# A change to a kernel

A Trainium2 kernel in raw Bass. Each change is traced through the code before it is run; then its result is given, and at the end why.

## The inputs

From the reference program:

~~~python
D_MODEL = 1024
BATCH = 1
SEQ = 128
DEPTH = 1
DEC_BATCH = 1
DEC_SEQ = 512
PAST_LEN = 128
GRID_W = 64
POOL_WIDTH = 512
POOL_GROUPS = 4
POOL_GROUP_DIM = POOL_WIDTH // POOL_GROUPS
POOL_WINDOWS = (2, 4, 8, 16)
N_RET_HEADS = 4
RET_DK = 128
RET_DV = 256
RET_QK_WIDTH = N_RET_HEADS * RET_DK
RET_V_WIDTH = N_RET_HEADS * RET_DV
IN_WIDTH = POOL_WIDTH + 2 * RET_QK_WIDTH + 2 * RET_V_WIDTH
RET_CHUNK = 128
N_BRANCHES = 2
N_EXPERTS = 16
EXPERT_FF = 2816
EC_CAPACITY_FACTOR = 2
ROPE_BASE = 10000.0
EPS = 1e-6
kernel_name = "hybrid_pool_retention_ec_moe_diffusion_step"
_drawn_inputs = setup_inputs
def setup_inputs(seed: int = 0) -> dict:
    key = jax.random.key(seed)
    ks = jax.random.split(key, 26)
    f32 = jnp.float32
    nrm = lambda k, shape, s: jax.random.normal(k, shape, f32) * s
    gamma0 = 1.0 - 2.0 ** (-5.0 - np.arange(N_RET_HEADS, dtype=np.float32))
    decay_init = jnp.asarray(np.log(-np.log(gamma0)).astype(np.float32))
    return {
        "x_prompt": nrm(ks[0], (BATCH, SEQ, D_MODEL), 1.0),
        "x_sample": nrm(ks[1], (DEC_BATCH, DEC_SEQ, D_MODEL), 1.0),
        "c": nrm(ks[2], (DEC_BATCH, D_MODEL), 1.0),
        "state_ret": nrm(ks[3], (DEC_BATCH, DEPTH, 2, N_RET_HEADS, RET_DK, RET_DV), 1.0),
        "c_ctx": nrm(ks[4], (D_MODEL,), 1.0),
        "w_ada": nrm(ks[5], (DEPTH, D_MODEL, 6 * D_MODEL), 0.5 * D_MODEL ** -0.5),
        "b_ada": nrm(ks[6], (DEPTH, 6 * D_MODEL), 0.02),
        "norm1_g": 1.0 + nrm(ks[7], (DEPTH, D_MODEL), 0.02),
        "w_in": nrm(ks[8], (DEPTH, D_MODEL, IN_WIDTH), D_MODEL ** -0.5),
        "w_pool": nrm(ks[9], (DEPTH, POOL_GROUPS, POOL_GROUP_DIM, POOL_GROUP_DIM), POOL_GROUP_DIM ** -0.5),
        "pool_scale": 1.0 + nrm(ks[10], (DEPTH, POOL_WIDTH), 0.02),
        "w_pool_out": nrm(ks[11], (DEPTH, POOL_WIDTH, D_MODEL), POOL_WIDTH ** -0.5),
        "ret_decay": decay_init[None, None, :] + nrm(ks[12], (DEPTH, 2, N_RET_HEADS), 0.05),
        "ret_gn_g": 1.0 + nrm(ks[13], (DEPTH, RET_V_WIDTH), 0.02),
        "w_ret_out": nrm(ks[14], (DEPTH, RET_V_WIDTH, D_MODEL), RET_V_WIDTH ** -0.5),
        "w_branch_gate": nrm(ks[15], (DEPTH, D_MODEL, N_BRANCHES * D_MODEL), D_MODEL ** -0.5),
        "b_branch_gate": nrm(ks[16], (DEPTH, N_BRANCHES * D_MODEL), 0.02),
        "w_out": nrm(ks[17], (DEPTH, D_MODEL, D_MODEL), D_MODEL ** -0.5),
        "norm2_g": 1.0 + nrm(ks[18], (DEPTH, D_MODEL), 0.02),
        "w_router": nrm(ks[19], (DEPTH, D_MODEL, N_EXPERTS), D_MODEL ** -0.5),
        "w_exp_gate": nrm(ks[20], (DEPTH, N_EXPERTS, D_MODEL, EXPERT_FF), D_MODEL ** -0.5),
        "w_exp_up": nrm(ks[21], (DEPTH, N_EXPERTS, D_MODEL, EXPERT_FF), D_MODEL ** -0.5),
        "w_exp_down": nrm(ks[22], (DEPTH, N_EXPERTS, EXPERT_FF, D_MODEL), EXPERT_FF ** -0.5),
        "final_norm_g": 1.0 + nrm(ks[23], (D_MODEL,), 0.02),
    }
def setup_inputs(seed=0):
    import zlib
    import numpy as np
    out = dict(_drawn_inputs(seed))
    spreads = {}
    factors = {'pool_scale': 8.0,
     'ret_gn_g': 8.0,
     'b_branch_gate': 8.0,
     'norm2_g': 8.0,
     'final_norm_g': 2.907}
    for name, (base, spread) in spreads.items():
        noise = np.random.default_rng([zlib.crc32(name.encode()), seed]).standard_normal(out[name].shape)
        drawn = base * np.exp(spread * noise) if base else spread * noise
        out[name] = __import__('jax').numpy.asarray(drawn.astype(out[name].dtype))
    for name, factor in factors.items():
        out[name] = (out[name] * factor).astype(out[name].dtype)
    return out
~~~

## The kernel

This version passes the check below. Parts that the changes do not touch are left out, as marked.

~~~python
import numpy as np
import concourse.bass as bass
from concourse import mybir
from contextlib import ExitStack
F32 = mybir.dt.float32
F32R = mybir.dt.float32r
I32 = mybir.dt.int32
U32 = mybir.dt.uint32
ALU = mybir.AluOpType
ACT = mybir.ActivationFunctionType
AX = mybir.AxisListType
P = 128
D = 1024
KT = D // P
L_S, L_P = 512, 128
NS = L_S // P
NT = NS + 1
T = L_S + L_P
# ... lines 19 to 24 left out
NE = 16
FF = 2816
C_S, C_P = 2 * L_S // NE, 2 * L_P // NE
# ... lines 28 to 41 left out
FH = FF // 2
Q = P // 4
NX = 3
FC = FH // 4
# ... lines 46 to 52 stand in the diff
UP_BANK = (5, 6, 7)
FN = FC // 2
STEP = (("g", 0), ("d", 0), ("g", 1), ("d", 1), ("g", 2), ("d", 2), ("d", 3), ("g", 3), ("u", 0), ("u", 1), ("u", 2), ("u", 3))
POS = {piece: t for t, piece in enumerate(STEP)}
# ... lines 57 to 61 left out
AHEAD = 6
SPARE_END = L_P + Q - C_P
# ... lines 64 to 132 left out
    for kind in ("q", "k"):
# ... lines 134 to 157 left out
    for kind in ("q", "k"):
# ... lines 159 to 164 left out
    for lt in ORDER:
# ... lines 166 to 173 left out
class Plan:
    def __init__(self, units, banks):
        self.at = {u: i for i, (u, _) in enumerate(units)}
# ... lines 177 to 179 left out
    def bank(self, u):
# ... lines 181 to 199 left out
def build(nc, x_prompt, x_sample, c, state_ret, c_ctx, w_ada, b_ada, norm1_g, w_in, w_pool, pool_scale,
# ... lines 201 to 203 left out
    with ctx:
        base = 16512
        def at(name, offset, shape, dt=F32):
            return nc.alloc_sbuf_tensor_at(name, shape, dt, offset=base + offset)
        A, X, CC, RT, HT, M0 = 0, 45056, 65536, 116736, 141312, 174080
# ... lines 209 to 258 left out
        small = misc("small", [P, 64])
        wr_sb = misc("wr_sb", [P, KT, NE])
        wp_sb = misc("wp_sb", [P, 4, P])
        dead = place[0]
# ... lines 263 to 284 left out
        ring = [at(f"ring{i}", o, [P, PIECE]) for i, o in enumerate(
# ... lines 286 to 302 left out
        top_v = at("top_v", dead + 30816, [NE, NX * Q])
        top_i = at("top_i", dead + 31200, [NE, CAP], U32)
        top_f = at("top_f", dead + 31584, [NE, NX * Q])
        x_g, xs_t = at("x_g", dead, [P, NX, DC]), at("xs_t", dead + 3072, [P, NX, KT * Q])
# ... lines 307 to 328 stand in the diff
        gate_p = at("gate_p", dead + 30496, [P, FTH, Q // 2])
        low, high, minus_high = kpow[:, 4:5], kpow[:, 5:6], kpow[:, 6:7]
        def unit(u):
            both = xu_a[:, :, 2 * u:2 * u + 2, :] if u < 8 else xu_b[:, :, 2 * u - 16:2 * u - 14, :]
# ... lines 333 to 335 left out
        bank = [ctx.enter_context(nc.psum_tensor(f"bank{i}", [P, 512], F32)) for i in range(8)]
        ada_ps = bank[7]
        h2_dram = nc.dram_tensor("h2_scratch", (T + Q - C_P, D), F32, kind="Internal").ap()
        acc_dram = nc.dram_tensor("acc_scratch", (T + Q - C_P, D), F32, kind="Internal").ap()
        h2_rows, acc_rows, ys_rows, yp_rows = (
            d.rearrange("t (c w) -> (t c) w", c=4) for d in (h2_dram, acc_dram, y_sample[0], y_prompt[0]))
        ada_dram = nc.dram_tensor("ada_scratch", (96, P), F32, kind="Internal").ap()
        def sem(name):
            return ctx.enter_context(nc.semaphore(name))
# ... lines 345 to 354 left out
        s_x2, s_fg = sem("s_x2done"), sem("s_fg")
        s_ms, s_sqrt, s_rstd, s_xn = sem("s_ms"), sem("s_sqrt"), sem("s_rstd"), sem("s_xn")
# ... lines 357 to 364 left out
        s_state, s_outst, s_stdma = sem("s_state"), sem("s_outst"), sem("s_stdma")
        s_mv, s_osq, s_on = sem("s_mv"), sem("s_osq"), sem("s_on")
# ... lines 367 to 373 stand in the diff
        s_mixfree = sem("s_mixfree")
        dve_step, act_step = sem("dve_step"), sem("act_step")
        s_sh2, s_lg = sem("s_sh2"), sem("s_lg")
        wo_full, wo_read = sem("wo_full"), sem("wo_read")
        s_h2, s_h2w, s_acc = sem("s_h2"), [sem(f"s_h2w{i}") for i in range(NT)], sem("s_acc")
        s_rmax, s_rexp, s_aff = sem("s_rmax"), sem("s_rexp"), sem("s_aff")
# ... lines 380 to 385 stand in the diff
        s_up2, s_upt, x_dve, x_act, s_xn2 = (sem(n) for n in ("s_up2", "s_upt", "x_dve", "x_act", "s_xn2"))
        s_hold = sem("s_hold")
        s_topp, s_xp, s_gath0 = sem("s_topp"), sem("s_xp"), sem("s_gath0")
# ... lines 389 to 394 stand in the diff
            r0 = SPARE_END + lt * P if lt < NS else 0
            return slice(r0, r0 + P)
# ... lines 397 to 414 left out
        def landed(n):
# ... lines 416 to 419 left out
        def load_vectors(eng, first, last):
            row = 0
            for i, v in enumerate((c[0], c_ctx, norm1_g[0], norm2_g[0], ret_gn_g[0], pool_scale[0],
                                   b_branch_gate[0], b_ada[0])):
                n = v.shape[0] // P
                if first <= i < last:
                    dst, landed = (cond_rows[row:row + n, :], s_cond) if i < 2 else (vec_rows[row - 16:row - 16 + n, :], s_vec)
# ... lines 427 to 430 left out
        def _(sp):
# ... lines 432 to 465 left out
            def gate_up(s, slot, up, i, e, half, ahead):
                sp.wait_ge(e_used, s + 1)
                src = (w_exp_gate, w_exp_up)[up][0, ahead:NE][expert_at(e)].rearrange("a (p k) f -> p (a k) f", k=KT)\
                    [:, 2 * i:2 * i + 2, (1 - half) * FH:(2 - half) * FH]
                sp.dma_start(ring[slot][:, 0:2 * FH].rearrange("p (k f) -> p k f", f=FH), src).then_inc(e_landed[slot], 16)
            def down(s, slot, i, e, half):
                sp.wait_ge(e_used, s + 1)
                src = w_exp_down[0, expert_at(e), (1 - half) * FH:(2 - half) * FH, :].rearrange("a (p f) d -> p (a f d)", f=FTH)\
                    [:, DOWN_AT[i] * D:(DOWN_AT[i] + DOWN_N[i]) * D]
                sp.dma_start(ring[slot][:, 0:DOWN_N[i] * D], src).then_inc(e_landed[slot], 16)
            def step(s, e, half, e_down):
                for t in range(RING):
                    slot = (FIRST + t) % RING
                    if half and t == EARLY - FIRST:
                        for lt in range(NT):
                            sp.wait_ge(s_h2w[lt], 16)
                    kind, i = STEP[t]
                    if kind == "d":
                        down(s + t, slot, i, e_down, 1 - half)
# ... lines 485 to 502 stand in the diff
        def _(pool):
# ... lines 504 to 517 left out
            ):
                pool.dma_start(dst, src).then_inc(s_const, 16)
# ... lines 520 to 618 left out
            for d in (h2_dram, acc_dram):
                pool.dma_start(d[L_P:SPARE_END, :], x_prompt[0, 0:Q - C_P, :]).then_inc(s_spare, 16)
# ... lines 621 to 627 left out
                pool.dma_start(x2[:, lt, :], x_dram(lt)).then_inc(s_x2in[lt], 16)
# ... lines 629 to 645 stand in the diff
            for cnd in range(2):
                for q in range(4):
                    pool.dma_start(g2_q[q * Q:(q + 1) * Q, cnd, :].rearrange("p (j q) -> p j q", j=2),
                                   ada_row(5, cnd)[:, 2 * q:2 * q + 2, :].to_broadcast([Q, 2, P])).then_inc(s_g2, 16)
# ... lines 650 to 661 stand in the diff
            hold()
            def expert(e):
# ... lines 664 to 668 left out
                pool.wait_ge(e_rows, NX * e + NX)
# ... lines 670 to 674 left out
            pool.wait_ge(e_comb, STEPS)
            pool.dma_start(fg_b[:], final_norm_g.rearrange("(a n) -> a n", a=1).to_broadcast([P, D])).then_inc(s_fg, 16)
            for q in range(4):
# ... lines 678 to 692 stand in the diff
            src = tr(("t", kind, lt))
            dst = (q_t if kind == "q" else k_t)[:, :, lt * P:(lt + 1) * P]
            nc.scalar.activation(dst, src[:, :].rearrange("p (a b) -> p a b", a=H), ACT.Copy).then_inc(tr_read["act"], 1)
        def on_t(h, u, tr):
            n = 2 if u < 2 else 1
            src = tr(("on", h, u))[:, 0:n * DV].rearrange("p (t a b) -> p a t b", t=n, a=2)
            dst = o_t[:, 2 * h:2 * h + 2, 2 * u * P:(2 * u + n) * P].rearrange("p a (t b) -> p a t b", t=n)
            nc.scalar.activation(dst, src, ACT.Copy).then_inc(tr_read["act"], 1)
        @block.scalar
        def _(act):
            steps = [0]
            def tick(ins):
                steps[0] += 1
                ins.then_inc(act_step, 1)
                act.wait_ge(act_step, steps[0])
            load_vectors(act, 0, 8)
            def split(nth):
# ... lines 710 to 712 left out
                act.wait_ge(*landed(INDEX[b]))
# ... lines 714 to 857 left out
            for b in MAIN:
# ... lines 859 to 866 left out
                for cc in range(4 if kind == "po" else 2):
                    for f in range(2):
# ... lines 869 to 890 left out
                        elif kind in ("sr", "sp"):
# ... lines 892 to 895 left out
                            dst, b0 = (mix, 8) if kind == "sr" else (sig_p, 0)
# ... lines 897 to 953 left out
            def evictions(r):
# ... lines 955 to 966 left out
                for c in range(4):
                    rows = slice(c * Q, c * Q + Q // 2)
                    nc.scalar.activation(silu_g[rows, 2, :], bank[1][rows, 0:FC], ACT.Copy).then_inc(e_evict, 1)
# ... lines 970 to 974 left out
            def up_copy(r):
                act.wait_ge(e_used, RING * r + RING + FIRST + RING)
                nc.scalar.activation(silu_g[:, 2, :], bank[UP_BANK[2]][:, 0:FC], ACT.Copy).then_inc(s_up2, 1)
            def even_step(e):
# ... lines 979 to 985 left out
                for j in range(2):
                    ins = nc.scalar.activation(xs_t[:, 2, :].rearrange("p (k t) -> p k t", t=Q)[:, :, j * Q // 2:(j + 1) * Q // 2],
                                               half, ACT.Copy)
                ins.then_inc(e_xt, 2)
            def odd_step(e):
# ... lines 991 to 1000 stand in the diff
                even_step(e)
                odd_step(e)
            evictions(STEPS - 2)
            silu(STEPS - 2)
# ... lines 1005 to 1024 stand in the diff
            def tick(ins):
                steps[0] += 1
                ins.then_inc(dve_step, 1)
                dve.wait_ge(dve_step, steps[0])
# ... lines 1029 to 1131 left out
            def rotate(s):
                kind, lt = "qk"[s // NT], s % NT
                dve.wait_ge(acc_read["act"], ACT_READ[kind, lt])
                if kind == "q":
                    if lt >= 2:
                        dve.wait_ge(tr_full, TR.full(("t", "q", lt - 2)))
                    dst = q_rope[:, lt % 2, :]
                else:
                    dst = k_n[:, lt, :]
# ... lines 1141 to 1198 left out
            def moments(h, u):
                tiles = range(2 * u, min(2 * u + 2, NT))
# ... lines 1201 to 1205 left out
                for lt in tiles:
                    done = s_mv
                    if u < 2:
                        steps[0] += 1
                        done = dve_step
# ... lines 1211 to 1325 left out
            def softmax(group, lo, n):
# ... lines 1327 to 1332 left out
                dve.wait_ge(s_rexp, group + 1)
                tick(nc.vector.reduce_sum(a, rows, AX.X))
                tick(nc.vector.reciprocal(b, a))
                nc.vector.tensor_tensor(rows, rows, b.unsqueeze(2).to_broadcast([P, n, NE]), ALU.mult).then_inc(s_aff, 1)
            def top_k(group, cap, c0):
                dve.wait_ge(tr_read["act"], TR_ACT["af", group, 0])
# ... lines 1339 to 1352 left out
            residual(2)
            second_norm(2)
            softmax(0, NS, 1)
            residual(3)
            second_norm(3)
            top_k(1, C_P, C_S)
            dve.wait_ge(s_top, C_P // 8)
            tick(nc.vector.tensor_copy(top_f[:, C_S:CAP], top_i[:, C_S:CAP]))
            own = ident[0:NE, NE - 1:NE]
            nc.vector.tensor_scalar(top_v[:, CAP:], top_v[:, C_S:CAP], own, None, ALU.mult)
            nc.vector.scalar_tensor_tensor(out=top_f[:, CAP:], in0=top_f[:, C_S:CAP], scalar=own,
                                           in1=edge[0:NE, 4, :], op0=ALU.mult, op1=ALU.add).then_inc(s_topp, 1)
# ... lines 1365 to 1370 stand in the diff
                nc.vector.tensor_copy(gate_all[:, :, x0:x1].rearrange("p e x -> p x e"), src).then_inc(gate_out, 1)
            def transpose_rows(x, dst=xs_t):
                return nc.vector.transpose(dst[:, x, :].rearrange("p (k t) -> p k t", k=KT),
                                           x_g[:, x, :].rearrange("p (r k) -> p k r", k=KT))
# ... lines 1375 to 1381 stand in the diff
            softmax(1, 0, NS)
            top_k(0, C_S, 0)
            dve.wait_ge(s_top, CAP // 8)
            nc.vector.tensor_copy(top_f[:, 0:C_S], top_i[:, 0:C_S]).then_inc(s_top, 1)
            lists(0, 0, 2, e_idx, s_idx)
# ... lines 1387 to 1393 stand in the diff
                ins.then_inc(s_xn2, 1)
# ... lines 1395 to 1404 left out
            def piece_sums(r, i, first, last):
                slot = (FIRST + POS["g", i]) % RING
                dve.wait_ge(e_landed[slot], 16 * r + (16 if slot >= FIRST else 32))
                w = ring[slot][:, 0:2 * FH].rearrange("p (k c n f) -> p k c n f", k=2, c=4, n=2)
                for j in range(first, last):
                    k, n, kk, nn, sign = SUMS[j]
                    nc.vector.tensor_tensor(sums[:, (N_SUM * i + j) % SUM_SLOTS], w[:, k, :, n, :], w[:, kk, :, nn, :],
                                            ALU.add if sign > 0 else ALU.subtract).then_inc(sums_done, 1)
            def gate_done(r, i):
                dve.wait_ge(e_used, RING * r + RING + FIRST + POS["g", i] + 1)
# ... lines 1415 to 1425 left out
            def combine(r):
# ... lines 1427 to 1453 left out
                nc.vector.tensor_tensor(gate_p[:], turned[:, :, 0:Q // 2], turned[:, :, Q // 2:], ALU.add).then_inc(e_comb, 1)
            def hidden(r, out):
                for x in range(2):
# ... lines 1457 to 1459 left out
                    nc.vector.tensor_tensor(hid[:, x, :], silu_g[:, x, :], bank[UP_BANK[x]][:, 0:FC], ALU.mult).then_inc(e_mul, 1)
                for x in range(2):
                    dve.wait_ge(e_mul, 2 * r + x + 4)
                    nc.vector.transpose(out[:, :, x * Q:(x + 1) * Q],
                                        hid[:, x, :].rearrange("p (r f) -> p f r", f=FTH)).then_inc(e_hid, 1)
# ... lines 1465 to 1469 left out
                nc.vector.tensor_tensor(out[:, :, 2 * Q:].rearrange("p f (j t) -> p f j t", j=2),
                                        turned.rearrange("p f (j t) -> p f j t", j=2),
# ... lines 1472 to 1478 stand in the diff
            tick(nc.vector.tensor_tensor(first, part[0], part[1], ALU.add))
            tick(nc.vector.tensor_tensor(first, first, part[2], ALU.add))
            tick(nc.vector.tensor_tensor(first, first, part[3], ALU.add))
# ... lines 1482 to 1486 left out
            dve.wait_ge(s_acc, 16 * NT)
# ... lines 1488 to 1490 left out
            def products(i):
                for x in range(NX):
                    dve.wait_ge(e_silu if x < 2 else e_comb, x % 2 + 1)
                    nc.vector.tensor_tensor(hid[:, x, :], silu_g[:, x, :], bank[UP_BANK[x]][:, 0:FC], ALU.mult).then_inc(e_mul, 1)
            def hidden_transpose(i, out):
                for x in range(NX):
                    dve.wait_ge(e_mul, NX * i + x + 1)
                    nc.vector.transpose(out[:, :, x * Q:(x + 1) * Q],
                                        hid[:, x, :].rearrange("p (r f) -> p f r", f=FTH)).then_inc(e_hid, 1)
            def scaled(dst, x):
                return nc.vector.scalar_tensor_tensor(
# ... lines 1502 to 1508 stand in the diff
                    scaled(out_rows[:, x, :], x).then_inc(e_out, 1)
            def rows_second(e):
                nc.vector.tensor_copy(idx_scatter[:].unsqueeze(1), idx_all[:, expert_at(e), :]).then_inc(e_idx, 1)
                for x in range(NX):
                    scaled(hid[:, x, 0:DC], x).then_inc(e_out, 1)
                for x in range(NX):
                    dve.wait_ge(e_out, 2 * NX * e + NX + x + 1)
                    nc.vector.tensor_tensor(out_rows[:, x, :], out_rows[:, x, :], hid[:, x, 0:DC], ALU.add).then_inc(e_rows, 1)
            def down_done(r):
                dve.wait_ge(e_used, RING * r + RING + FIRST + POS["d", 3] + 1)
            def even_step(e):
                nc.vector.tensor_copy(idx_gather[:].unsqueeze(1), idx_all[:, expert_at(e + 1), :]).then_inc(e_idx, 1)
# ... lines 1521 to 1529 left out
            def odd_step(e):
# ... lines 1531 to 1533 left out
                dve.wait_ge(e_rows, NX * e + NX)
                combine(2 * e + 1)
# ... lines 1536 to 1545 stand in the diff
            products(0)
            hidden_transpose(0, hid_t)
            with dve.Fori(0, NE - 1) as e:
                even_step(e)
                odd_step(e)
            done = 2 * NX * (NE - 1)
            step_sums(STEPS - 2)
            down_done(STEPS - 2)
# ... lines 1554 to 1581 stand in the diff
            def acc(u):
# ... lines 1583 to 1594 left out
            def ada(b):
                n = INDEX["ada", b]
                pe.wait_ge(*landed(n))
# ... lines 1598 to 1867 left out
            def router(i):
                lt = ORDER[i]
                pe.wait_ge(tr_read["act"], TR_READ_H2[lt])
                for k in range(KT):
                    ins = mm(bank[LG_BANK[lt]][:, lt * NE:(lt + 1) * NE], h2_t[:, i % 2, k * P:(k + 1) * P], wr_sb[:, k, :],
                             start=k == 0, stop=k == KT - 1)
                    if i == 3 and k == 0:
                        ins.then_inc(e_used, EARLY - 3)
                ins.then_inc(s_lg, 1)
            def aff_transpose(group, tiles):
                pe.wait_ge(s_aff, 2 - group)
                o = tr(("af", group, 0))
                for lt in tiles:
                    ins = transpose(o[0:NE, (lt % NS) * P:(lt % NS + 1) * P], aff[:, lt, :])
                    if lt == 0:
                        ins.then_inc(e_used, RING - EARLY)
                ins.then_inc(tr_full, 1)
            def spread(unit, top, tiles):
                o = tr(unit)
                for x in tiles:
                    for c in range(4):
# ... lines 1889 to 1901 stand in the diff
                pe.wait_ge(w_lo_done, NTH["wo", j])
                for i in range(2):
                    if j == 0:
                        wo_banks(i)
                    for kk in range(2):
                        if i == 0:
                            pe.wait_ge(s_glo, 24 + 2 * (2 * j + kk + 1))
                        for z in range(3):
                            for c in range(2):
# ... lines 1911 to 1913 left out
                                elif j == 3 and kk == 1 and z + i + c == 0:
                                    ins.then_inc(e_used, 1)
# ... lines 1916 to 1938 left out
            h2_transpose(4)
# ... lines 1940 to 1947 stand in the diff
                prompt_rows(t)
            def keep_warm(n):
                for i in range(n):
                    mm(bank[3][0:Q, 0:P], ident[:, 0:Q], ident[:, 0:P], start=True, stop=True)
# ... lines 1952 to 1958 stand in the diff
                w = ring[slot][:, 0:DOWN_N[i] * D].rearrange("p (f d) -> p f d", d=D)
                for j in range(DOWN_N[i]):
                    f = DOWN_AT[i] + j
                    for x in range(NX):
                        for c in range(4):
                            ins = mm(bank[5 + x // 2][c * Q:(c + 1) * Q, x % 2 * DC:(x % 2 + 1) * DC],
                                     hid_t[:, f, x * Q:(x + 1) * Q], w[:, j, c * DC:(c + 1) * DC],
                                     start=f == 0 and x != 1, stop=f == FTH - 1, skip_group_check=True)
                ins.then_inc(e_used, 1)
            def gate(r, i, slot):
# ... lines 1969 to 1980 left out
                ins.then_inc(e_used, 1)
            def up(i, slot):
                w = ring[slot][:, 0:2 * FH].rearrange("p (k f) -> p k f", f=FH)
                for x in range(NX) if i else reversed(range(NX)):
                    for kk in range(2):
                        k = 2 * i + kk
                        for c in range(4):
                            ins = mm(bank[UP_BANK[x]][c * Q:(c + 1) * Q, 0:FC], xs_t[:, x, k * Q:(k + 1) * Q],
                                     w[:, kk, c * FC:(c + 1) * FC], start=k == 0, stop=k == KT - 1)
                    if i == 3 and x < 2:
# ... lines 1991 to 1998 stand in the diff
                    kind, i = STEP[t]
# ... lines 2000 to 2006 left out
                    if (kind, i) == ("u", 0):
                        pe.wait_ge(e_xt, r + 2)
                        pe.wait_ge(e_out, NX * r + NX)
                    pe.wait_ge(e_landed[slot], 16 * r + (16 if slot >= FIRST else 32))
                    if kind == "g":
                        gate(r, i, slot)
                    elif kind == "d":
# ... lines 2014 to 2021 stand in the diff
                w = ring[slot][:, 0:DOWN_N[i] * D].rearrange("p (f d) -> p f d", d=D)
                for j in range(DOWN_N[i]):
                    f = DOWN_AT[i] + j
                    for c in range(4):
# ... lines 2026 to 2046 stand in the diff
           + [(k, 0, T, 2 * k + 2) for k in range(2, KT)])
# ... lines 2048 to 2088 left out
~~~

## The check

Each version is built for the chip and then run in the instruction-level simulator with its race detector on. The run must end, and the outputs must be finite and agree with the reference within bounds. A version can fail by a data race, a semaphore race, a deadlock, NaN or inf, wrong values, a read of memory that it has not written, or a refusal by the build. The simulator fills memory that was never written with NaN and refuses most reads of bytes that still belong to an earlier tile.

## Change 1, to the kernel above

~~~diff
--- before.py
+++ after.py
@@ -46,7 +46,11 @@
 DC = D // 4
 RING = 12
 STEPS = 2 * NE
-FIRST = 8
+FIRST = 6
+EARLY_PIECES = (("g", 0), ("g", 1), ("u", 0), ("u", 1), ("u", 2), ("u", 3), ("g", 2), ("g", 3))
+Y_ORDER = (4, 0, 1, 2, 3)
+ROW_ORDER = (2, 0, 1)
+NI = 6
 PIECE = 3 * D
 DOWN_AT, DOWN_N = (0, 3, 6, 9), (3, 3, 3, 2)
 EARLY = 9
@@ -307,22 +311,23 @@
         silu_g, hid = at("silu_g", dead + 6144, [P, NX, FC]), at("hid", dead + 10368, [P, NX, FC])
         hid_t, hid_last = at("hid_t", dead + 14592, [P, FTH, NX * Q]), at("hid_last", dead + 18816, [P, FTH, NX * Q])
         g2_q, out_rows = at("g2_q", dead + 23040, [P, 2, DC]), at("out_rows", dead + 25088, [P, NX, DC])
-        idx_all = at("idx_all", dead + 31968, [P, NE, NX], I32)
+        idx_all = at("idx_all", dead + 32544, [P, NE, NI], I32)
         gate_all = at("gate_all", dead + 32160, [P, NE, NX])
         gate_cur = at("gate_cur", dead + 32352, [P, NX])
-        idx_gather = at("idx_gather", dead + 32384, [P, NX], I32)
-        idx_scatter = at("idx_scatter", dead + 32416, [P, NX], I32)
+        idx_gather = at("idx_gather", dead + 32384, [P, NI], I32)
+        idx_scatter = at("idx_scatter", dead + 32416, [P, NI], I32)
         warm_idx, warm_rows = at("warm_idx", dead + 32448, [16, 1], I32), at("warm_rows", dead + 25856, [16, P])
         fg_b = at("fg_b", A + 36864, [P, D])
-        assert dead + 32544 <= 229344 - base, dead
+        assert dead + 32928 <= 229344 - base, dead
         y_tile = at("y_tile", A + 40960, [P, NT, D])
         y_sq = at("y_sq", dead + 6144, [P, D])
         fg_q = at("fg_q", dead + 28160, [P, DC])
         same_row = at("same_row", dead + 31232, [P, P])
         idx_last = at("idx_last", dead + 32480, [P, 2], I32)
         sums = at("sums", A + 36864, [P, SUM_SLOTS, 4, FN])
+        extra = [at(f"extra{i}", A + 36864 + 12288 * i, [P, PIECE]) for i in range(2)]
         own_low = at("own_low", A + 59392, [P, 2, FN])
-        xu_a, xu_b = at("xu_a", 12288 + 8192, [P, KT // 2, 16, Q // 2]), at("xu_b", 98304 + 11264, [P, KT // 2, 4, Q // 2])
+        xu_a, xu_b = at("xu_a", 98304 + 8192, [P, KT // 2, 16, Q // 2]), at("xu_b", 122880 + 11264, [P, KT // 2, 4, Q // 2])
         xs_n = at("xs_n", 171008, [P, NX, KT * Q])
         v_pair, own_sum, v_back = (at(n, dead + 18816 + 1408 * i, [P, 2, FN]) for i, n in enumerate(("v_pair", "own_sum", "v_back")))
         v_both = at("v_both", dead + 29184, [P, FN])
@@ -367,7 +372,7 @@
         s_adar, s_adaw, s_bc = sem("s_adar"), sem("s_adaw"), sem("s_bc")
         s_gsil, s_gmul, s_ghi, s_glo = sem("s_gsil"), sem("s_gmul"), sem("s_ghi"), sem("s_glo")
         acc_read["state"], acc_read["product"] = s_state, s_gmul
-        s_outr = sem("s_outr")
+        s_outr, s_outp = sem("s_outr"), sem("s_outp")
         s_last, s_row, s_rsq, s_rsum, s_rroot, s_rfin = (sem(n) for n in ("s_last", "s_row", "s_rsq", "s_rsum", "s_rroot", "s_rfin"))
         s_pool, s_pooled = sem("s_pool"), sem("s_pooled")
         s_x2in = [sem(f"s_x2in{i}") for i in range(NT)]
@@ -380,6 +385,7 @@
         s_top, s_idx = sem("s_top"), sem("s_idx")
         e_landed = [sem(f"e_landed{i}") for i in range(RING)]
         e_used = sem("e_used")
+        x_landed, e_extra = [sem("x_landed0"), sem("x_landed1")], sem("e_extra")
         e_silu, e_mul, e_hid, e_xt, e_rows = (sem(n) for n in ("e_silu", "e_mul", "e_hid", "e_xt", "e_rows"))
         s_spare = sem("s_spare")
         sums_done, e_comb, e_evict, e_pair, e_up = (sem(n) for n in ("sums_done", "e_comb", "e_evict", "e_pair", "e_up"))
@@ -389,6 +395,8 @@
         e_out, e_idx, e_gath, s_g2 = sem("e_out"), sem("e_idx"), sem("e_gath"), sem("s_g2")
         s_warm, s_zero, s_eps, s_fin, s_y, s_out = sem("s_warm"), sem("s_zero"), sem("s_eps"), [sem(f"s_fin{i}") for i in range(NT)], sem("s_y"), sem("s_out")
         block = ctx.enter_context(nc.Block())
+        def early_piece(t):
+            return (ring[t], e_landed[t]) if t < FIRST else (extra[t - FIRST], x_landed[t - FIRST])
         def x_dram(lt):
             return x_sample[0, lt * P:(lt + 1) * P, :] if lt < NS else x_prompt[0]
         def scratch_rows(lt):
@@ -485,18 +493,19 @@
                     else:
                         gate_up(s + t, slot, int(kind == "u"), i, e, half, 1 - half)
             for t in range(FIRST):
-                gate_up(t, t, t // 4, t % 4, 0, 0, 0)
+                gate_up(t, t, int(EARLY_PIECES[t][0] == "u"), EARLY_PIECES[t][1], 0, 0, 0)
             with sp.Fori(0, NE - 1) as e:
                 step(2 * RING * e + FIRST, e, 1, e)
                 step(2 * RING * e + FIRST + RING, e, 0, e)
             step(2 * RING * (NE - 1) + FIRST, NE - 1, 1, NE - 1)
             for i in range(4):
-                down(STEPS * RING - 4 + i, FIRST + i, i, NE - 1, 1)
-            for lt in range(NT):
-                sp.wait_ge(s_y, lt + 1)
+                down((STEPS - 1) * RING + FIRST + i, FIRST + i, i, NE - 1, 1)
+            for j, lt in enumerate(Y_ORDER):
+                sp.wait_ge(s_y, j + 1)
                 dst = y_sample[0, lt * P:(lt + 1) * P, :] if lt < NS else y_prompt[0]
-                sp.dma_start(dst, y_tile[:, lt, :]).then_inc(s_out, 16)
-            sp.wait_ge(s_out, 16 * NT)
+                sp.dma_start(dst, y_tile[:, lt, :]).then_inc(s_out if lt < NS else s_outp, 16)
+            sp.wait_ge(s_out, 16 * NS)
+            sp.wait_ge(s_outp, 16)
             sp.wait_ge(s_outr, 16 * NX)
             sp.wait_ge(s_stdma, 16 * 2 * H)
         @block.gpsimd
@@ -629,17 +638,28 @@
             def gather_rows(idx, x, landed):
                 pool.indirect_dma_start(x_g[:, x, :], None, h2_rows, bass.IndirectOffsetOnAxis(idx[:, x:x + 1], 0))\
                     .then_inc(landed, 16)
+            def prompt_slots(c):
+                return slice(c * Q, c * Q + C_P)
+            def gather_prompt(idx, source):
+                for c in range(4):
+                    pool.indirect_dma_start(x_g[prompt_slots(c), 2, :], None, source,
+                                            bass.IndirectOffsetOnAxis(idx[0:C_P, 2 + c:3 + c], 0)).then_inc(e_gath, 16)
             for i, lt in enumerate(ORDER):
                 if i == NT - 1:
                     pool.wait_ge(s_spare, 32)
                     pool.wait_ge(s_h2w[NS], 16)
                     pool.wait_ge(tr_read["dve"], TR_DVE["ix", 1, 0])
-                    pool.indirect_dma_start(x_g[:, 2, :], None, h2_rows[0:4 * SPARE_END],
-                                            bass.IndirectOffsetOnAxis(idx_all[:, 0, 2:3], 0)).then_inc(e_gath, 16)
+                    gather_prompt(idx_all[:, 0, :], h2_rows[0:4 * SPARE_END])
                 pool.wait_ge(s_h2, 2 * i + 2)
                 pool.dma_start(acc_dram[scratch_rows(lt), :], x2[:, lt, :]).then_inc(s_acc, 16)
                 pool.dma_start(h2_dram[scratch_rows(lt), :], h2[:, i % 2, :]).then_inc(s_h2w[lt], 16)
             pool.wait_ge(s_acc, 16 * NT)
+            for t in range(FIRST, 8):
+                dst, landed = early_piece(t)
+                i = EARLY_PIECES[t][1]
+                pool.dma_start(dst[:, 0:2 * FH].rearrange("p (k f) -> p k f", f=FH),
+                               w_exp_gate[0, 0].rearrange("(p k) f -> p k f", k=KT)[:, 2 * i:2 * i + 2, FH:2 * FH])\
+                    .then_inc(landed, 16)
             for lt in range(NT):
                 pool.wait_ge(s_h2w[lt], 16)
             pool.wait_ge(tr_full, TR.full(("h2", ORDER[-1], 1)))
@@ -650,12 +670,16 @@
             def hold():
                 nc.gpsimd.tensor_tensor(small[:, 62:64], kpow[:, 0:2], kpow[:, 0:2], ALU.add).then_inc(s_hold, 1)
             def gather(idx):
-                for x in range(NX):
+                for x in range(2):
                     gather_rows(idx, x, e_gath)
+                gather_prompt(idx, h2_rows)
             def scatter():
-                for x in range(NX):
+                for x in range(2):
                     pool.indirect_dma_start(acc_rows, bass.IndirectOffsetOnAxis(idx_scatter[:, x:x + 1], 0), out_rows[:, x, :],
                                             None, compute_op=ALU.add).then_inc(s_acc, 16)
+                for c in range(4):
+                    pool.indirect_dma_start(acc_rows, bass.IndirectOffsetOnAxis(idx_scatter[0:C_P, 2 + c:3 + c], 0),
+                                            out_rows[prompt_slots(c), 2, :], None, compute_op=ALU.add).then_inc(s_acc, 16)
             pool.wait_ge(e_idx, 1)
             gather_rows(idx_all[:, 0, :], 0, s_gath0)
             gather_rows(idx_all[:, 0, :], 1, e_gath)
@@ -678,15 +702,19 @@
                 pool.dma_start(fg_q[q * Q:(q + 1) * Q, :],
                                final_norm_g.rearrange("(a n) -> a n", a=4)[q:q + 1, :].to_broadcast([Q, DC])).then_inc(s_fg, 16)
             pool.wait_ge(e_xt, 2 * NE)
-            pool.wait_ge(s_acc, 16 * NT + 16 * NX * (NE - 1))
-            for lt in range(NT):
-                pool.dma_start(y_tile[:, lt, :], acc_dram[scratch_rows(lt), :]).then_inc(s_fin[lt], 16)
+            pool.wait_ge(s_acc, 16 * NT + 16 * NI * (NE - 1))
             for x in range(NX):
                 pool.indirect_dma_start(x_g[:, x, :], None, acc_rows, bass.IndirectOffsetOnAxis(idx_all[:, NE - 1, x:x + 1], 0))\
                     .then_inc(e_gath, 16)
-            pool.wait_ge(s_out, 16 * NT)
-            for x in range(NX):
-                pool.wait_ge(s_rfin, x + 1)
+            pool.wait_ge(e_landed[FIRST + 3], 16 * STEPS)
+            for lt in Y_ORDER:
+                pool.dma_start(y_tile[:, lt, :], acc_dram[scratch_rows(lt), :]).then_inc(s_fin[lt], 16)
+            for j, x in enumerate(ROW_ORDER):
+                if j == 0:
+                    pool.wait_ge(s_outp, 16)
+                else:
+                    pool.wait_ge(s_out, 16 * NS)
+                pool.wait_ge(s_rfin, j + 1)
                 rows, idx = (ys_rows, idx_last[:, x:x + 1]) if x < 2 else (yp_rows, idx_all[:, NE - 1, x:x + 1])
                 pool.indirect_dma_start(rows, bass.IndirectOffsetOnAxis(idx, 0), out_rows[:, x, :], None).then_inc(s_outr, 16)
         def qk_t(kind, lt, tr):
@@ -991,10 +1019,10 @@
                 evictions(2 * e + 1)
                 silu(2 * e + 1)
                 up_copy(2 * e + 1)
-            act.wait_ge(e_used, RING + 3)
+            act.wait_ge(e_used, RING + 1)
             act.wait_ge(e_xt, 2)
             unit_copies(None, xs_t)
-            act.wait_ge(e_used, RING + 4)
+            act.wait_ge(e_extra, 2)
             for x in range(NX):
                 nc.scalar.activation(silu_g[:, x, :], bank[x][:, 0:FC], ACT.Silu).then_inc(e_silu if x < 2 else e_comb, 1)
             with act.Fori(0, NE - 1) as e:
@@ -1005,20 +1033,34 @@
             up_copy(STEPS - 2)
             nc.scalar.activation(small[:, 60:61], small[:, 46:47], ACT.Sqrt).then_inc(s_sqrt, 1)
             act.wait_ge(e_hid, NX * STEPS)
-            for lt in range(NT):
+            def y_root(j):
+                lt = Y_ORDER[j]
                 act.wait_ge(s_fin[lt], 16)
                 nc.scalar.activation(y_sq[:], y_tile[:, lt, :], ACT.Square, accum_out=small[:, lt:lt + 1])\
                   .then_inc(act_step, 1)
-                act.wait_ge(act_step, NT + lt + 1)
+                act.wait_ge(act_step, NT + j + 1)
                 nc.scalar.activation(small[:, 16 + lt:17 + lt], small[:, lt:lt + 1], ACT.Sqrt, bias=small[:, 46:47],
                                      scale=1.0 / D).then_inc(s_sqrt, 1)
-            for x in range(NX):
-                act.wait_ge(s_row, x + 1)
-                nc.scalar.activation(y_sq[:, x * DC:(x + 1) * DC], out_rows[:, x, :], ACT.Square,
+            def row_square(j):
+                x = ROW_ORDER[j]
+                act.wait_ge(s_row, j + 1)
+                nc.scalar.activation(hid[:, x, 0:DC], out_rows[:, x, :], ACT.Square,
                                      accum_out=small[:, 5 + x:6 + x]).then_inc(s_rsq, 1)
-                act.wait_ge(s_rsum, x + 1)
+            def row_root(j):
+                x = ROW_ORDER[j]
+                act.wait_ge(s_rsum, j + 1)
                 nc.scalar.activation(small[:, 8 + x:9 + x], bank[UP_BANK[x]][:, 0:1], ACT.Sqrt, bias=small[:, 46:47],
                                      scale=1.0 / D).then_inc(s_rroot, 1)
+            row_square(0)
+            row_square(1)
+            row_root(0)
+            y_root(0)
+            row_square(2)
+            row_root(1)
+            y_root(1)
+            row_root(2)
+            for j in range(2, NT):
+                y_root(j)
         @block.vector
         def _(dve):
             steps = [0]
@@ -1365,6 +1407,8 @@
             def lists(group, x0, x1, index_out, gate_out):
                 src = tr(("ix", group, 0))[:, x0 * NE:x1 * NE].rearrange("p (x e) -> p x e", e=NE)
                 base = kpow[:, 2 + (group == 0):3 + (group == 0)]
+                for c in range(1, 4) if group else ():
+                    nc.vector.tensor_scalar(idx_all[:, :, 2 + c], src[:, 0, :], 4.0, float(c), ALU.mult, ALU.add)
                 nc.vector.tensor_scalar(idx_all[:, :, x0:x1].rearrange("p e x -> p x e"), src, 4.0, base,
                                         ALU.mult, ALU.add).then_inc(index_out, 1)
                 src = tr(("ga", group, 0))[:, x0 * NE:x1 * NE].rearrange("p (x e) -> p x e", e=NE)
@@ -1375,7 +1419,7 @@
             residual(4)
             lists(1, 2, 3, tr_read["dve"], tr_read["dve"])
             second_norm(4)
-            dve.wait_ge(e_gath, 16)
+            dve.wait_ge(e_gath, 64)
             tick(transpose_rows(2))
             own_x = xs_t[:, 2, :].rearrange("p (k t) -> p k t", k=KT)
             nc.vector.tensor_copy(own_x[:, :, Q // 2:], own_x[:, :, 0:Q // 2]).then_inc(s_xp, 1)
@@ -1387,7 +1431,7 @@
             src = tr(("ix", 0, 0))[:, 0:2 * NE].rearrange("p (x e) -> p x e", e=NE)[:, :, NE - 1]
             nc.vector.tensor_scalar(idx_last[:], src, 4.0, kpow[:, 2:3], ALU.mult, ALU.add)
             def x_transpose(e):
-                dve.wait_ge(e_gath, 16 * NX * e + 32)
+                dve.wait_ge(e_gath, 16 * NI * e + 80 - 16 * NI)
                 dve.wait_ge(e_xt, 2 * e)
                 for x in range(NX):
                     ins = transpose_rows(x, xs_n)
@@ -1472,7 +1516,7 @@
                                         gate_p[:].unsqueeze(2).to_broadcast([P, FTH, 2, Q // 2]), ALU.mult).then_inc(e_hid, 1)
             dve.wait_ge(s_gath0, 16)
             transpose_rows(0)
-            dve.wait_ge(e_gath, 32)
+            dve.wait_ge(e_gath, 80)
             transpose_rows(1).then_inc(e_xt, 2)
             part = [ident[:, c * Q:(c + 1) * Q] for c in range(4)]
             first = same_row[:, 0:Q]
@@ -1502,7 +1546,7 @@
                     out=dst, in0=bank[5 + x // 2][:, x % 2 * DC:(x % 2 + 1) * DC], scalar=gate_cur[:, x:x + 1],
                     in1=g2_q[:, x // 2, :], op0=ALU.mult, op1=ALU.mult)
             def rows_first(e):
-                dve.wait_ge(s_acc, 16 * NT + 16 * NX * e)
+                dve.wait_ge(s_acc, 16 * NT + 16 * NI * e)
                 nc.vector.tensor_copy(gate_cur[:].unsqueeze(1), gate_all[:, expert_at(e), :]).then_inc(s_idx, 1)
                 dve.wait_ge(s_idx, e + 2)
                 for x in range(NX):
@@ -1536,10 +1580,11 @@
                 next_sums(2 * e + 2)
                 piece_sums(2 * e + 2, 1, 0, 2)
                 hidden(2 * e + 1, hid_t)
-            dve.wait_ge(e_used, RING + 3)
+            dve.wait_ge(e_used, RING + 1)
             nc.vector.memset(unit(V5)[:, :, Q // 2:], 0.0)
             nc.vector.memset(unit(V6)[:, :, 0:Q // 2], 0.0)
             unit_sums(xs_t, 1)
+            dve.wait_ge(e_extra, 2)
             next_sums(0)
             piece_sums(0, 1, 0, 2)
             dve.wait_ge(e_used, RING + FIRST)
@@ -1554,28 +1599,39 @@
             rows_first(NE - 1)
             combine(STEPS - 2)
             hidden(STEPS - 2, hid_last)
-            dve.wait_ge(s_fg, 16 * 5)
-            for lt in range(NT):
-                dve.wait_ge(s_sqrt, 2 * NT + 1 + lt + 1)
+            def y_scale(j):
+                lt = Y_ORDER[j]
+                dve.wait_ge(s_sqrt, 2 * NT + 1 + j + 1)
                 tick(nc.vector.reciprocal(small[:, 24 + lt:25 + lt], small[:, 16 + lt:17 + lt]))
                 nc.vector.scalar_tensor_tensor(out=y_tile[:, lt, :], in0=y_tile[:, lt, :], scalar=small[:, 24 + lt:25 + lt],
                                                in1=fg_b[:], op0=ALU.mult, op1=ALU.mult).then_inc(s_y, 1)
-            dve.wait_ge(e_gath, 16 * NX * NE + 32)
+            def row_sum(j):
+                x = ROW_ORDER[j]
+                dve.wait_ge(s_last, j + 1)
+                nc.vector.scalar_tensor_tensor(out=hid[:, x, 0:DC], in0=bank[x][:, 0:DC], scalar=gate_cur[:, x:x + 1],
+                                               in1=g2_q[:, x // 2, :], op0=ALU.mult, op1=ALU.mult).then_inc(e_out, 1)
+                dve.wait_ge(e_rows, NX * (NE - 1) + x + 1)
+                dve.wait_ge(e_out, done + NX + j + 1)
+                nc.vector.tensor_tensor(out_rows[:, x, :], out_rows[:, x, :], hid[:, x, 0:DC], ALU.add).then_inc(s_row, 1)
+            def row_scale(j):
+                x = ROW_ORDER[j]
+                dve.wait_ge(s_rroot, j + 1)
+                tick(nc.vector.reciprocal(small[:, 11 + x:12 + x], small[:, 8 + x:9 + x]))
+                nc.vector.scalar_tensor_tensor(out=out_rows[:, x, :], in0=out_rows[:, x, :], scalar=small[:, 11 + x:12 + x],
+                                               in1=fg_q[:], op0=ALU.mult, op1=ALU.mult).then_inc(s_rfin, 1)
+            dve.wait_ge(s_fg, 16 * 5)
+            dve.wait_ge(e_gath, 16 * NI * (NE - 1) + 80 + 16 * NX)
             for x in range(NX):
                 dve.wait_ge(e_out, done + x + 1)
                 nc.vector.tensor_tensor(out_rows[:, x, :], out_rows[:, x, :], x_g[:, x, :], ALU.add).then_inc(e_rows, 1)
             dve.wait_ge(e_hid, NX * STEPS)
-            for x in range(NX):
-                dve.wait_ge(s_last, x + 1)
-                nc.vector.scalar_tensor_tensor(out=hid[:, x, 0:DC], in0=bank[x][:, 0:DC], scalar=gate_cur[:, x:x + 1],
-                                               in1=g2_q[:, x // 2, :], op0=ALU.mult, op1=ALU.mult).then_inc(e_out, 1)
-                dve.wait_ge(e_rows, NX * (NE - 1) + x + 1)
-                dve.wait_ge(e_out, done + NX + x + 1)
-                nc.vector.tensor_tensor(out_rows[:, x, :], out_rows[:, x, :], hid[:, x, 0:DC], ALU.add).then_inc(s_row, 1)
-                dve.wait_ge(s_rroot, x + 1)
-                tick(nc.vector.reciprocal(small[:, 11 + x:12 + x], small[:, 8 + x:9 + x]))
-                nc.vector.scalar_tensor_tensor(out=out_rows[:, x, :], in0=out_rows[:, x, :], scalar=small[:, 11 + x:12 + x],
-                                               in1=fg_q[:], op0=ALU.mult, op1=ALU.mult).then_inc(s_rfin, 1)
+            for j in range(NX):
+                row_sum(j)
+            row_scale(0)
+            for j in range(NT):
+                y_scale(j)
+            row_scale(1)
+            row_scale(2)
         @block.tensor
         def _(pe):
             mm = nc.tensor.matmul
@@ -1889,13 +1945,14 @@
                         ins = mm(o[c * Q:(c + 1) * Q, x * NE:(x + 1) * NE], top[:, x * Q:(x + 1) * Q], ident[0:NE, 0:NE],
                                  start=True, stop=True)
                 ins.then_inc(tr_full, 1)
-            def gate_up(up, i, slot, tiles):
-                w = ring[slot][:, 0:2 * FH].rearrange("p (k f) -> p k f", f=FH)
+            def gate_up(t, tiles):
+                kind, i = EARLY_PIECES[t]
+                w = early_piece(t)[0][:, 0:2 * FH].rearrange("p (k f) -> p k f", f=FH)
                 for kk in range(2):
                     k = 2 * i + kk
                     for x in tiles:
                         for c in range(4):
-                            ins = mm(bank[UP_BANK[x] if up else x][c * Q:(c + 1) * Q, 0:FC], xs_t[:, x, k * Q:(k + 1) * Q],
+                            ins = mm(bank[UP_BANK[x] if kind == "u" else x][c * Q:(c + 1) * Q, 0:FC], xs_t[:, x, k * Q:(k + 1) * Q],
                                      w[:, kk, c * FC:(c + 1) * FC], start=k == 0, stop=k == KT - 1)
                 return ins
             for j in range(4):
@@ -1940,8 +1997,8 @@
             router(4)
             aff_transpose(0, range(NS))
             def prompt_rows(t):
-                pe.wait_ge(e_landed[t], 16)
-                gate_up(t // 4, t % 4, t, (2,))
+                pe.wait_ge(early_piece(t)[1], 16)
+                gate_up(t, (2,))
             pe.wait_ge(wo_read, 2 * NT)
             pe.wait_ge(s_xp, 1)
             for t in range(AHEAD):
@@ -1952,7 +2009,7 @@
             pe.wait_ge(s_top, CAP // 8 + 1)
             spread(("ix", 0, 0), top_f, (0, 1))
             spread(("ga", 0, 0), top_v, (0, 1))
-            for t in range(AHEAD, FIRST):
+            for t in range(AHEAD, 8):
                 keep_warm(1 + t - AHEAD)
                 prompt_rows(t)
             def down(i, slot):
@@ -1991,8 +2048,8 @@
                         ins.then_inc(e_up, 1)
                 ins.then_inc(e_used, 1)
             pe.wait_ge(e_xt, 1)
-            for t in range(FIRST):
-                gate_up(t // 4, t % 4, t, (0, 1)).then_inc(e_used, 1)
+            for t in (0, 1, 6, 7, 2, 3, 4, 5):
+                gate_up(t, (0, 1)).then_inc(e_used if t < FIRST else e_extra, 1)
             with pe.Fori(0, STEPS - 1) as r:
                 for t in range(RING):
                     slot = (FIRST + t) % RING
@@ -2014,8 +2071,9 @@
                         down(i, slot)
                     else:
                         up(i, slot)
-            def row_sums(x):
-                pe.wait_ge(s_rsq, x + 1)
+            def row_sums(j):
+                x = ROW_ORDER[j]
+                pe.wait_ge(s_rsq, j + 1)
                 mm(bank[UP_BANK[x]][:, 0:1], same_row[:], small[:, 5 + x:6 + x], start=True, stop=True).then_inc(s_rsum, 1)
             def down_last(x, i):
                 slot = FIRST + i
@@ -2026,21 +2084,17 @@
                         ins = mm(bank[x][c * Q:(c + 1) * Q, 0:DC], hid_last[:, f, x * Q:(x + 1) * Q],
                                  w[:, j, c * DC:(c + 1) * DC], start=f == 0, stop=f == FTH - 1)
                 return ins
-            for i in range(2):
+            for i in range(3):
                 pe.wait_ge(e_landed[FIRST + i], 16 * STEPS)
                 for x in range(NX):
                     if i == 0:
                         pe.wait_ge(e_hid, NX * (STEPS - 1) + x + 1)
                     down_last(x, i)
-            for x in range(NX):
-                for i in range(2, 4):
-                    if x == 0:
-                        pe.wait_ge(e_landed[FIRST + i], 16 * STEPS)
-                    ins = down_last(x, i)
-                    if x and i == 2:
-                        row_sums(x - 1)
-                ins.then_inc(s_last, 1)
-            row_sums(NX - 1)
+            pe.wait_ge(e_landed[FIRST + 3], 16 * STEPS)
+            for x in ROW_ORDER:
+                down_last(x, 3).then_inc(s_last, 1)
+            for j in range(NX):
+                row_sums(j)
 N_CONST = 6
 A1_SH, A1_SC = 256, 288
 H_UNITS = ([(0, 0, L_S, 1), (1, 0, L_S, 2), (0, L_S, T, 3), (1, L_S, T, 4)]
~~~

### Trace

1. The diff, hunk by hunk.
- FIRST goes 8→6; EARLY_PIECES, Y_ORDER, ROW_ORDER and NI=6 are new.
- idx_all, idx_gather and idx_scatter widen to 6 columns. extra0/1 go at A+36864, over `sums`. xu_a and xu_b move.
- New semaphores: s_outp, x_landed, e_extra.
- SP loads six early pieces; Pool loads g2 and g3 into the extras.
- The prompt gather and scatter become four 16-row DMAs each.
- The tail is reordered on ACT, DVE, PE, SP and Pool.
- `lists` writes idx columns 3..5.
- The e_gath and s_acc counts change in five places.
- PE early pieces run in order 0,1,6,7,2,3,4,5.

2. Ring arithmetic with FIRST=6. Step 0 loads slots 6..11 at s=6..11, then slot 0 at s=12, which waits `e_used` ≥ 13. The early pieces in slots 0..5 give six increments, from 12 to 18 = RING+FIRST. `dve.wait_ge(e_used, RING + FIRST)` therefore means piece t=5 (u3) is done, and g2 and g3 precede it on PE, whose matmuls complete in program order. The last downs use s=(31)*12+6+i = 378+i. Slot 6 waits 379, which is 18+12*30+1, the use of that slot at r=30. Slot 9 lands 31+1=32 times, matching `16 * STEPS`. These agree.

3. Where does xu_a now sit? It takes 4*16*16*4 = 4096 bytes after 8192 bytes of a 12288-byte slot. Only d3 (two rows of D, 8192 bytes) leaves that tail free. d3 has POS 6: slot (8+6)%12=2 before, slot 0 now. The wait moved from RING+3 (slot 2 used) to RING+1 (slot 0 used), which fits slot 0 at 98304. The ring offsets are left out. xu_b uses the 1024 bytes past 11264, which suits a gate or up slot; slots 1..5 all hold such pieces now.

4. Extras. extra0 covers 36864..49152 and extra1 49152..61440, with 11264 bytes filled in each. Pool issues them after `pool.wait_ge(s_acc, 16 * NT)`, so the stores that read x2 have completed. DVE writes `sums` after `dve.wait_ge(e_extra, 2)`, set by PE's reads of both. ACT's Silu takes the same wait, and by then banks 0 and 1 have all four gate pieces. Bank 2 has them from prompt_rows, which runs t=0..7. The earlier owner of bytes 36864..45056 is left out.

5. Accumulation groups. PE visits g0,g1,g2,g3 then u0..u3 for tiles 0 and 1, in banks 0,1 and 5,6. Each group starts at k=0 and no two share a bank and a 32-partition quadrant. For tile 2, bank 2 stays open across `spread`; in the old order it already held finished sums there, unread, so no transposes can have been landing on it.

6. Prompt gather. C_P=16. `spread` puts the same tokens in each quarter, so partitions 0..15 of column 2+c must hold 4*token+c. Column 2 at quarter 0 gives +0 and the new loop gives 1..3. Those three writes have no increment, but the column-2 write that follows does. VectorE is strict FIFO, and the Trainium skill's Vector engine page says the next op does not start until the pipe empties, so Pool's wait covers them.

7. x_g partitions 16..31 of each quarter in column 2 are no longer gathered first. Are they consumed? The first transpose moves them into own_x's second half, which `tensor_copy(own_x[:, :, Q // 2:], own_x[:, :, 0:Q // 2])` overwrites. In the loop, ACT fills both halves of xs_t column 2 from the one `half`. The stale lanes appear to be dropped; what earlier wrote those bytes is left out.

8. Index space. idx_gather ends at 32384+24=32408, idx_scatter at 32440, idx_all at 32544+384=32928, matching the assert. `dead` cannot be formed from the printed lines.

9. e_gath counts, by hand. Initially the prompt gather gives 4*16=64 and row x=1 gives 16, so 80; x=0 goes to s_gath0. Waits of 64 and then 80 match, and x=1 is issued only after e_idx, which DVE sets after its wait for 64. Each loop gather adds 2*16+4*16=96. After the gather for expert k the total is 80+96k: 176 for k=1, 272 for k=2, 1520 for k=15. The final wait 96*15+80+48=1568 agrees.

10. x_transpose waits `16 * NI * e + 80 - 16 * NI`. What is its argument? The call is left out, but the old formula fixes it. The old total after expert k's gather was 32+48k, confirmed by the old final wait 48*16+32. The old wait was 48*arg+32, so arg = k fits. `dve.wait_ge(e_xt, 2 * e)` agrees: e_xt starts at 2 and gains 2 per expert, so xs_n is free for expert k at 2k. An argument of k-1 would have let the old kernel read before its gather; k+1 would have waited for a gather not yet requested.

11. Hence the new wait is 96k-16: 80 for k=1, already reached before the loop; 176 for k=2, reached by expert 1's gather; 1424 for k=15, reached by expert 14's. Each is one whole gather of six DMAs short.

12. Does another printed line close it? `x_transpose` goes on to `dve.wait_ge(e_xt, 2 * e)`, which concerns xs_n only, then reads x_g through `transpose_rows(x, xs_n)`. even_step's e_idx increment merely requests the gather. No printed line between orders the DMA write of x_g before this read. The DMA engines page of the Trainium skill says only the full count shows that data landed.

13. Other counts. s_acc: six scatters per expert, `16 * NI * e` in rows_first and 15*96 at the end, consistent. The six scatter-adds hit distinct rows within an expert.

14. Tail. SP stores tile 4 first under s_outp, and Pool's x=2 row store waits for it; x=0,1 wait for `16 * NS`. down_last finishes banks 2,0,1 in ROW_ORDER, while row_sums writes banks 7,5,6. ACT's row squares overwrite hid after s_row, past DVE's read. The ACT and DVE orders show no cycle.

15. Weighing. The ring, bank and tail changes balance. The x_transpose wait is short by 96 on every loop trip, so the indirect gather writes x_g while VectorE may read it. Stale rows could also spoil values, but the unordered pair should be flagged first, at expert 1. The residual doubt is the unprinted call. The forecast is a data race on x_g.

Verdict before the run: it fails with a data race (chance of passing: 9 in 100).

### Result

The version read memory that it had not written, or went out of bounds.

~~~text
RuntimeError: Attempt to read data for sbuf tensor x_g_160 (id: 117) accessed memory that's potentially conflicting with
  - sh2_prompt_153 (line 211, 
~~~

## Trying a fix

The message, cut after line 211, reports a read of `x_g` whose bytes still belong to `sh2_prompt`. `gather_prompt` writes only `prompt_slots(c)` of column 2: partitions 0..15 of each quarter, 64 of 128. `tick(transpose_rows(2))` reads all 128. The old gather also rewrote the other 64; step 7 saw them dropped afterwards, but the read itself is refused. They must be owned by `x_g` before the transpose. Pool can fill the column just before `gather_prompt`, where the old full gather wrote it, and must wait before the DMAs overwrite part. Separately, `x_transpose` waits 96k-16 where expert k's gather ends at 80+96k, likely with argument k. Its subtraction must go too.

~~~diff
--- before.py
+++ after.py
@@ -373,5 +373,5 @@
         s_gsil, s_gmul, s_ghi, s_glo = sem("s_gsil"), sem("s_gmul"), sem("s_ghi"), sem("s_glo")
         acc_read["state"], acc_read["product"] = s_state, s_gmul
-        s_outr, s_outp = sem("s_outr"), sem("s_outp")
+        s_outr, s_outp, s_xfill = sem("s_outr"), sem("s_outp"), sem("s_xfill")
         s_last, s_row, s_rsq, s_rsum, s_rroot, s_rfin = (sem(n) for n in ("s_last", "s_row", "s_rsq", "s_rsum", "s_rroot", "s_rfin"))
         s_pool, s_pooled = sem("s_pool"), sem("s_pooled")
@@ -650,4 +650,6 @@
                     pool.wait_ge(s_h2w[NS], 16)
                     pool.wait_ge(tr_read["dve"], TR_DVE["ix", 1, 0])
+                    nc.gpsimd.memset(x_g[:, 2, :], 0.0).then_inc(s_xfill, 1)
+                    pool.wait_ge(s_xfill, 1)
                     gather_prompt(idx_all[:, 0, :], h2_rows[0:4 * SPARE_END])
                 pool.wait_ge(s_h2, 2 * i + 2)
@@ -1432,5 +1434,5 @@
             nc.vector.tensor_scalar(idx_last[:], src, 4.0, kpow[:, 2:3], ALU.mult, ALU.add)
             def x_transpose(e):
-                dve.wait_ge(e_gath, 16 * NI * e + 80 - 16 * NI)
+                dve.wait_ge(e_gath, 16 * NI * e + 80)
                 dve.wait_ge(e_xt, 2 * e)
                 for x in range(NX):
~~~

The memset gives `x_g` all of column 2, its completion wait orders the four gathers after it, and their 64 reaches DVE. Later prompt gathers leave zeros in the unused lanes. The second edit waits for 176 at k=1 and 1520 at k=15, both reachable. It would deadlock if the unprinted call passed k+1, but then the old 48*arg+32 would have stalled too. The remaining risk is a hidden fault in the early extras or the reordered tail. Chance of passing: 70 in 100.

The patched version passed the check.

The run confirms the patch as a whole; it was not run on a chip. The memset makes the read legal and changes no result. Raising the wait to `16 * NI * e + 80` cures a separate race, if the left-out call passes k, as the try infers. No run tested either hunk alone. `pool.wait_ge(s_xfill, 1)` holds the prompt gathers until the fill completes, which is needed because both write the same lanes.

## Why change 1 failed

The deciding rule is the stated check's: most reads of bytes that still belong to an earlier tile are refused, this one among them, whether or not their values are used. Before the change, the gather on all 128 partitions protected this read.

The memset changes no result here: `nc.vector.tensor_copy(own_x[:, :, Q // 2:], own_x[:, :, 0:Q // 2])` overwrites the lanes. By the code, a chip would read stale bytes and discard them.

The trace in hindsight. Step 7 went wrong. It found the ungathered lanes, asked "Are they consumed?", and closed with "The stale lanes appear to be dropped". It assumed that only a used value matters, although the check refuses the read itself.

Step 15 then ranked a loop fault first, though `tick(transpose_rows(2))` runs before the loop.

Steps 9 to 12 stand on recount, with the argument inferred from the old formula. The patched version waits for the full total. The race in the failing version was not run, as the simulator stopped earlier; on a chip it could give stale rows.

Step 6 rested on the drain between Vector ops. The Vector engine page of the Trainium skill says that this drain is not a data-visibility fence, so the citation does not close that step.

Step 1 also miscounts: six printed waits on `e_gath` or `s_acc` change, four on `e_gath` and two on `s_acc`, not five. Steps 9 to 13 do treat all six, so nothing rested on the slip.

To carry over. When a DMA into a tile is narrowed to some partitions, compare the partitions that all writes of that tile have reached with those that a later instruction reads. For most reads, a lane that is read before any write of that tile has reached it fails this check, even where its value is thrown away. A lane that an earlier write of the same tile filled, and that no other tile has written since, does not: after the memset, the loop's narrow gathers pass. Judge separately whether those values reach a result.
